# A change to a kernel

A Trainium2 kernel in Tile for eight cores. Each change is traced through the code before it is run; then its result is given, and at the end why.

## The inputs

From the reference program:

~~~python
D_MODEL = 1024
BATCH = 1
SEQ = 1024
DEPTH = 2
CHUNK = 64
NORM_EPS = 1e-6
A_HEAD_DIM = 64
A_WIDTH = D_MODEL // 2
A_HEADS = A_WIDTH // A_HEAD_DIM
A_DECAY_LORA = 64
A_ICLR_LORA = 64
A_VRES_LORA = 32
A_GATE_LORA = 128
A_GN_EPS = 64e-5
B_HEAD_DIM = 128
B_WIDTH = D_MODEL // 2
B_HEADS = B_WIDTH // B_HEAD_DIM
B_CONV = 4
EVEN_IN = 3 * A_WIDTH + 4 * B_WIDTH + 2 * B_HEADS
MIX_WIDTH = A_WIDTH + B_WIDTH
C_HEAD_DIM = 64
C_HEADS = D_MODEL // C_HEAD_DIM
C_WIDTH = C_HEADS * C_HEAD_DIM
C_WINDOW_CHUNKS = 8
C_MAX_REL = 256
D_FF = 4 * D_MODEL
PLE_DIM = 256
N_EVEN = (DEPTH + 1) // 2
N_ODD = DEPTH // 2
kernel_name = 'hybrid_rwkv7_gdn_chunkattn_trunk'
~~~

The reference program's inputs, by name, type and shape, before any split over the cores:

~~~text
x: bfloat16 [1, 1024, 1024]
p: bfloat16 [2, 1, 1024, 256]
norm_mix_g: bfloat16 [2, 1024]
norm_ffn_g: bfloat16 [2, 1024]
even_w_in: bfloat16 [1, 1024, 3592]
rwkv_mu_proj: bfloat16 [1, 3, 512]
rwkv_mu_lora: bfloat16 [1, 3, 1024]
rwkv_w0: bfloat16 [1, 512]
rwkv_w1: bfloat16 [1, 1024, 64]
rwkv_w2: bfloat16 [1, 64, 512]
rwkv_a0: bfloat16 [1, 512]
rwkv_a1: bfloat16 [1, 1024, 64]
rwkv_a2: bfloat16 [1, 64, 512]
rwkv_g1: bfloat16 [1, 1024, 128]
rwkv_g2: bfloat16 [1, 128, 512]
rwkv_k_k: bfloat16 [1, 512]
rwkv_k_a: bfloat16 [1, 512]
rwkv_r_k: bfloat16 [1, 8, 64]
rwkv_ln_g: bfloat16 [1, 512]
rwkv_ln_b: bfloat16 [1, 512]
rwkv_v_mu: bfloat16 [0, 1024]
rwkv_v0: bfloat16 [0, 512]
rwkv_v1: bfloat16 [0, 1024, 32]
rwkv_v2: bfloat16 [0, 32, 512]
gdn_conv_w: bfloat16 [1, 4, 1536]
gdn_a_log: bfloat16 [1, 4]
gdn_dt_bias: bfloat16 [1, 4]
gdn_norm_g: bfloat16 [1, 128]
even_w_out: bfloat16 [1, 1024, 1024]
attn_w_qkv: bfloat16 [1, 1024, 3072]
attn_q_g: bfloat16 [1, 64]
attn_k_g: bfloat16 [1, 64]
attn_rel_bias: bfloat16 [1, 16, 513]
attn_w_out: bfloat16 [1, 1024, 1024]
mlp_w1: bfloat16 [2, 1024, 4096]
mlp_w2: bfloat16 [2, 4096, 1024]
ple_w_proj: bfloat16 [2, 256, 1024]
ple_norm_g: bfloat16 [2, 1024]
ple_w_gate: bfloat16 [2, 1024, 1024]
~~~

## The kernel

This version passes the check below. Parts that the changes do not touch are left out, as marked.

~~~python
import math
import numpy as np
import concourse.bass as bass
from concourse import mybir
from concourse.kernels.custom_comms.operand import DstId, remote_transfer
from concourse.kernels.custom_comms.subchip_allgather import plan
from concourse.libnrt import PhysicalAddress, get_dma_mask_from_physical, logical_to_physical_core_id
AF = mybir.ActivationFunctionType
ALU = mybir.AluOpType
AX = mybir.AxisListType
BF = mybir.dt.bfloat16
FH = mybir.dt.float16
F32 = mybir.dt.float32
FR = mybir.dt.float32r
ALL = [list(range(8))]
MESH = ("core_a", "core_b", "hbm")
ET = mybir.EngineType
ENGS = {ET.PE, ET.Activation, ET.DVE, ET.Pool}
DEBUG = []
def input_shard_spec():
    return {
        "p": (None, None, MESH, None),
        "rwkv_mu_proj": (None, None, MESH),
        "rwkv_w0": (None, MESH), "rwkv_a0": (None, MESH),
        "rwkv_k_k": (None, MESH), "rwkv_k_a": (None, MESH),
        "rwkv_ln_g": (None, MESH), "rwkv_ln_b": (None, MESH),
        "rwkv_w2": (None, None, MESH), "rwkv_a2": (None, None, MESH), "rwkv_g2": (None, None, MESH),
        "rwkv_r_k": (None, MESH, None),
        "attn_rel_bias": (None, MESH, None),
    }
# ... lines 31 to 51 left out
class Emit:
    def __init__(self, tc, ins, outs):
        self.tc, self.nc, self.ins, self.outs = tc, tc.nc, ins, outs
    def dbg(self, name, ap):
        if name not in DEBUG:
            return
        nc = self.nc
        shp = list(ap.shape)
        d = nc.dram_tensor(name, shp, F32)
        t = self.dbgp.tile(shp, F32, name="dbg_" + name)
        nc.vector.tensor_copy(t[:], ap)
        nc.sync.dma_start(out=d[tuple(slice(None) for _ in shp)], in_=t[:])
    def pst(self, shape=(128, 512), dt=F32):
        if self.psx is not None:
            self.flip ^= 1
            if self.flip:
                return self.psx.tile(list(shape), dt, name="ps", tag="psx")
        return self.psp.tile(list(shape), dt, name="ps", tag="ps")
    def fill(self, ps, n, w=512):
        for _ in range(n):
            self.nc.tensor.matmul(ps[:, 0:w], self.id16, self.fillsrc[:, 0:w], start=True, stop=True)
    def piece(self, key, pool, gate=None):
        nc, ins = self.nc, self.ins
        nm, i, q = key
        t = pool.tile([128, 8, 1024], BF, name="wst", tag="wst")
# ... lines 77 to 85 left out
        elif nm == "wg":
            src = ins["ple_w_gate"][i].rearrange("(k p) n -> p k n", p=128)
        else:
            src = ins["attn_w_out"][0].rearrange("(k p) n -> p k n", p=128)
        nc.sync.dma_start(out=t[:], in_=src)
        return t
    def rms_rows(self, pool, x, gB, out, nm):
        nc = self.nc
        junk = pool.tile([128, 1024], BF, name="junk", tag="junk")
        ssq = pool.tile([128, 1], F32, name="ssq" + nm)
        nc.scalar.activation(junk[:], x, AF.Square, accum_out=ssq[:])
        rs = pool.tile([128, 1], F32, name="rs" + nm)
        nc.vector.tensor_scalar(rs[:], ssq[:], 1.0 / 1024, 1e-6, op0=ALU.mult, op1=ALU.add)
        nc.gpsimd.tensor_tensor(rs[:], rs[:], self.mhalf[:, 0:1], op=ALU.pow)
        nc.vector.scalar_tensor_tensor(out, x, rs[:, 0:1], gB, op0=ALU.mult, op1=ALU.mult)
    def transpose8(self, src, dst):
        nc = self.nc
        ps = self.pst((128, 1024), FH)
        for k in range(8):
            nc.tensor.transpose(ps[:, k * 128:(k + 1) * 128], src[:, k * 128:(k + 1) * 128], self.id16)
        d = dst.rearrange("p k t -> p (k t)")
        nc.vector.tensor_copy(d[:, 0:512], ps[:, 0:512])
        nc.scalar.activation(d[:, 512:1024], ps[:, 512:1024], AF.Copy)
    def setup(self):
        nc, ins, cp = self.nc, self.ins, self.cp
# ... lines 111 to 113 left out
        cf = cp.tile([128, f.shape[1]], F32, name="cf")
        ch = cp.tile([128, h.shape[1]], FH, name="ch")
# ... lines 116 to 118 left out
        s = lambda i: cf[:, i * 128:(i + 1) * 128]
        self.le32, self.gt32, self.cle, self.clt, self.cgt, self.oe, self.oo = [s(i) for i in range(7)]
        self.co2 = cf[:, 7 * 128:7 * 128 + 2]
        self.id16 = ch[:, 0:128]
# ... lines 123 to 126 left out
        self.blk16 = ch[:, o:o + 128]
        self.mask4 = ch[:, o + 128:o + 640]
        self.mhalf = cp.tile([128, 64], F32, name="mhalf")
        nc.vector.memset(self.mhalf[:], -0.5)
        self.phalf = cp.tile([128, 8], F32, name="phalf")
        nc.vector.memset(self.phalf[:], 0.5)
        self.ones_bf = cp.tile([128, 128], BF, name="ones_bf")
        nc.vector.memset(self.ones_bf[:], 1.0)
        self.id32r = cp.tile([128, 128], FR, name="id32r")
        self.le32r = cp.tile([128, 128], FR, name="le32r")
        self.cr = [cp.tile([128, 128], FR, name=f"cr{i}") for i in range(3)]
        self.co2r = cp.tile([128, 2], FR, name="co2r")
        self.bias = cp.tile([128, 4], F32, name="biasc")
        for i, v in enumerate((1e-6, math.log(0.5), math.log(0.5 * 128 ** -0.5), math.log(0.125))):
            nc.vector.memset(self.bias[:, i:i + 1], v)
    def bcast_row(self, pool, src, n, nm, eng=None):
        t = pool.tile([128, n], BF, name=nm)
        (eng or self.nc.gpsimd).dma_start(out=t[:], in_=src.to_broadcast([128, n]))
        return t
    def load_a(self, pa):
        nc, ins, pid = self.nc, self.ins, self.pid
        B, C1 = self.B, self.C1
        g0 = self.g0 = pa.tile([128, 8], BF, name="g0")
        mul = self.mul = pa.tile([128, 3, 8], BF, name="mul")
        mup = self.mup = pa.tile([128, 2], BF, name="mup")
        win = ins["even_w_in"][0].rearrange("(k p) n -> p k n", p=128)
        wA = self.wA = pa.tile([128, 8, 322], BF, name="wA")
        wB = self.wB = pa.tile([128, 8, 256], BF, name="wB")
        lw = self.lw = pa.tile([128, 8, 256], BF, name="lw")
# ... lines 156 to 158 left out
        for c in range(4):
            xt = pa.tile([128, 2, 1024], BF, name="xt", tag="xt", bufs=4)
            ld(out=xt[:], in_=x[c])
            self.xts.append(xt)
        with nc.allow_non_contiguous_dma("small"):
            nc.scalar.activation(self.bias[0:1, 0:1], self.bias[0:1, 0:1], AF.Copy)
            nc.scalar.dma_start(out=g0[:], in_=ins["norm_mix_g"][0:1, :].rearrange("o (k p) -> p (o k)", p=128))
            nc.gpsimd.memset(mup[64:128, 1:2], 0.0)
# ... lines 167 to 171 left out
            self.rb = [pa.tile([1, 513], BF, name=f"rb{h}") for h in range(2)]
# ... lines 173 to 184 left out
            cw = self.cw = C1.tile([128, 3, 4], BF, name="cw")
# ... lines 186 to 190 left out
            al = self.al = C1.tile([128, 2], BF, name="al")
# ... lines 192 to 195 left out
        wa2 = self.wa2 = B.tile([128, 128], BF, name="wa2")
# ... lines 197 to 199 left out
        g2 = self.g2 = B.tile([128, 64], BF, name="g2")
        ld(out=g2[:], in_=ins["rwkv_g2"][0])
        wa0 = self.wa0 = B.tile([1, 4, 128], BF, name="wa0")
# ... lines 203 to 208 left out
        self.ngB = B.tile([128, 64], BF, name="ngB")
        ld(out=self.ngB[:], in_=ins["gdn_norm_g"][0:1, bass.ds((pid % 2) * 64, 64)].to_broadcast([128, 64]))
    def rel_bias(self, P):
        nc = self.nc
        self.bm = [self.cp.tile([128, 640], BF, name=f"bm{h}") for h in range(2)]
        for h in range(2):
            rb = self.rb[h]
            rv = P.tile([1, 768], BF, name=f"rv{h}")
            nc.gpsimd.tensor_copy(rv[:, 0:383], rb[:, 512:513].to_broadcast([1, 383]))
            nc.gpsimd.tensor_copy(rv[:, 383:768], rb[:, 128:513][:, ::-1])
            sd = nc.dram_tensor(f"rvd{h}", [1, 768], BF)
            nc.sync.dma_start(out=sd[:, :], in_=rv[:])
            sk = nc.dram_tensor(f"rvs{h}", [128, 768], BF)
# ... lines 222 to 225 left out
    def fold(self, w, a, b, eng="v"):
        nc = self.nc
        w16 = w[:].bitcast(FH)
        for k in range(8):
            if eng[k % len(eng)] == "v":
                nc.vector.tensor_scalar(w16[:, k, a:b], w[:, k, a:b], self.g0[:, k:k + 1], None, op0=ALU.mult)
            else:
                nc.scalar.activation(w16[:, k, a:b], w[:, k, a:b], AF.Copy, scale=self.g32[:, k:k + 1])
    def front(self, pa, K, C, R):
        nc, tc, pid = self.nc, self.tc, self.pid
        B = self.B
        V, A, G = nc.vector, nc.scalar, nc.gpsimd
        z = [None] + [pa.tile([128, 1027], FH, name=f"z{i}") for i in (1, 2)]
        z3 = pa.tile([128, 1025], FH, name="z3")
        z4 = pa.tile([128, 1025], FH, name="z4")
        hT = self.hT = pa.tile([128, 8, 1026], FH, name="hT")
# ... lines 242 to 245 left out
        Bb = self.Bb = K.tile([128, 8, 2, 64], FH, name="Bb")
        Kb = self.Kb = K.tile([128, 8, 2, 64], FH, name="Kb")
        self.Kd = K.tile([128, 8, 2, 128], FH, name="Kd")
        ssq = pa.tile([128, 8], F32, name="ssq")
        rs = pa.tile([128, 8], F32, name="rs")
# ... lines 251 to 253 left out
        def square(c):
            junk = pa.tile([128, 1024], BF, name="junk", tag="junk", bufs=1)
            A.activation(junk[:], xt(c), AF.Square, accum_out=ssq[:, c:c + 1])
        def rsq(c):
            V.tensor_scalar(rs[:, c:c + 1], ssq[:, c:c + 1], 1.0 / 1024, 1e-6, op0=ALU.mult, op1=ALU.add)
            G.tensor_tensor(rs[:, c:c + 1], rs[:, c:c + 1], self.mhalf[:, 0:1], op=ALU.pow)
        def scale(c):
            hns[c] = pa.tile([128, 1024], FH, name="hn", tag="hn", bufs=2)
            V.tensor_scalar(hns[c][:], xt(c), rs[:, c:c + 1], None, op0=ALU.mult)
        def trans(c):
            ps = pss[c] = self.pst((128, 1024), FH)
            for k in range(8):
                nc.tensor.transpose(ps[:, k * 128:(k + 1) * 128], hns[c][:, k * 128:(k + 1) * 128], self.id16)
        def evac(c):
            V.tensor_copy(hT[:, :, 2 + c * 128:130 + c * 128], pss[c][:].rearrange("p (k t) -> p k t", k=8))
        def proj(w, off, n, hf, zt, pad):
            ps = self.pst()
            for k in range(8):
                nc.tensor.matmul(ps[0:n, :], w[:, k, off:off + n], hT[:, k, 2 + hf * 512:514 + hf * 512], start=(k == 0), stop=(k == 7))
            return lambda: A.activation(zt[0:n, pad + hf * 512:pad + hf * 512 + 512], ps[0:n, :], AF.Copy)
        self.g32 = pa.tile([128, 8], F32, name="g32")
        V.tensor_copy(self.g32[:], self.g0[:])
# ... lines 276 to 293 left out
        gmu = pa.tile([128, 3, 8], F32, name="gmu")
        gmv = pa.tile([128, 3, 8], F32, name="gmv")
# ... lines 296 to 298 left out
        la, lb = [pa.tile([128, 2, 1024], BF, name="xt", tag="xt", bufs=4)[:].bitcast(FH).rearrange("p a (b c) -> p (a b) c", c=256) for _ in range(2)]
# ... lines 300 to 302 left out
        ho = pa.tile([128, 8, 130], FH, name="ho")
# ... lines 304 to 310 left out
        mf = pa.tile([128, 4], F32, name="mf")
        V.tensor_copy(mf[:, 0:2], self.mup[:])
        V.tensor_scalar(mf[:, 2:4], self.mup[:], -1.0, 1.0, op0=ALU.mult, op1=ALU.add)
        dm = pa.tile([128, 4, 128], FH, name="dm")
# ... lines 315 to 319 left out
        self.rk = B.tile([128, 8, 128], FH, name="rk")
        self.vg = B.tile([128, 8, 128], FH, name="vg")
        def mix(j, h):
            zt, d = ((z3, self.rk), (z4, self.vg))[j]
            ps = self.pst()
            for i in range(4):
                t0 = (h * 4 + i) * 128
                nc.tensor.matmul(ps[:, i * 128:(i + 1) * 128], zt[:, t0 + 1:t0 + 129], dm[:, 2 + j, :], start=True, stop=False)
                nc.tensor.matmul(ps[:, i * 128:(i + 1) * 128], zt[:, t0:t0 + 128], dm[:, j, :], start=False, stop=True)
            V.tensor_copy(d[:, h * 4:h * 4 + 4, :].rearrange("p c t -> p (c t)"), ps[:])
        self.rel_bias(pa)
        pl = self.pst()
        for i in range(2):
            for w, o in ((la, 2), (lb, 1)):
                for k in range(8):
                    nc.tensor.matmul(pl[:, i * 128:(i + 1) * 128], w[:, k, i * 128:(i + 1) * 128], ho[:, k, o:o + 128], start=(o == 2 and k == 0), stop=(o == 1 and k == 7))
        hm = pa.tile([128, 256], FH, name="hm")
        A.activation(hm[0:64, 0:128], pl[0:64, 0:128], AF.Tanh)
        tg = pa.tile([128, 128], FH, name="tg")
# ... lines 339 to 341 left out
        hid = self.hid = B.tile([128, 8, 256], FH, name="hid")
# ... lines 343 to 351 left out
        def conv(i, hf):
            n = 64 if i == 2 else 128
            if hf == 0:
                s[i] = (C if i == 2 else pa).tile([n, 1024], FH, name=f"s{i}")
            st = s[i]
            ps = self.pst()
            for t in range(4):
                nc.tensor.matmul(ps[0:n, :], dg[0:n, i * 4 + t, 0:n], z[i][0:n, t + hf * 512:t + hf * 512 + 512], start=(t == 0), stop=(t == 3))
            th = pa.tile([128, 512], FH, name="thc", tag="thc", bufs=2)
            A.activation(th[0:n, :], ps[0:n, :], AF.Tanh, scale=0.5)
            V.scalar_tensor_tensor(st[:, hf * 512:hf * 512 + 512], th[0:n, :], 1.0, ps[0:n, :], op0=ALU.add, op1=ALU.mult)
        sqs = []
        def sumsq(i, hf):
            sq = pa.tile([128, 512], BF, name="gsq", tag="gsq", bufs=2)
            V.tensor_tensor(sq[:], s[i][:, hf * 512:hf * 512 + 512], s[i][:, hf * 512:hf * 512 + 512], op=ALU.mult)
            def mm():
                ps = self.pst()
                nc.tensor.matmul(ps[:], self.ones_bf[:], sq[:], start=True, stop=True)
                ln = self.lns[1 - i]
                A.activation(ln[:, hf, :], ps[:], AF.Ln, scale=0.25, bias=self.bias[:, 0:1])
            return mm
        r, k, v = self.rk[:, :, 0:64], self.rk[:, :, 64:128], self.vg[:, :, 0:64]
        self.V = v
# ... lines 375 to 377 left out
        t1 = R.tile([128, 8, 64], FH, name="t1")
        tt(t1[:], k, bc(self.kkB), ALU.mult)
        sq = R.tile([128, 8, 64], F32, name="sq", tag="f2", bufs=2)
        A.activation(sq[:], t1[:], AF.Square)
        ev[0]()
        rn = R.tile([128, 8], F32, name="rn")
# ... lines 384 to 389 left out
        kah = R.tile([128, 64], F32, name="kah")
        V.tensor_scalar(kah[:], self.kaB[:], 0.5, None, op0=ALU.mult)
        kam = R.tile([128, 64], F32, name="kam")
# ... lines 393 to 398 left out
        dg = pa.tile([128, 12, 128], FH, name="dg")
        cw32 = pa.tile([128, 12], F32, name="cw32")
        V.tensor_copy(cw32[:], self.cw[:].rearrange("p a b -> p (a b)"))
        for i in (1, 2):
            n = 64 if i == 2 else 128
            for t in range(4):
                V.tensor_scalar(dg[0:n, i * 4 + t, 0:n], self.id16[0:n, 0:n], cw32[0:n, i * 4 + t:i * 4 + t + 1], None, op0=ALU.mult)
        kk = R.tile([128, 8, 64], FH, name="kk")
# ... lines 407 to 420 left out
        sgw = R.tile([128, 8, 128], F32, name="sgw")
        for h in range(2):
            A.activation(sgw[:, h * 4:h * 4 + 4, :].rearrange("p c j -> p (c j)"), psw[h][:], AF.Tanh, scale=0.5)
        sg = R.tile([128, 8, 64], FR, name="sg")
# ... lines 425 to 434 left out
        aa = R.tile([128, 8, 64], FH, name="aa")
        V.tensor_scalar(aa[:], tha, 0.5, 0.5, op0=ALU.mult, op1=ALU.add)
        bb = self.bb = R.tile([128, 8, 64], FH, name="bb")
        tt(bb[:], kk[:], aa[:], ALU.mult)
        eG, eGn, eX, eS = [R.tile([128, 8, 64], F32, name=f"e{n}") for n in "GNXS"]
        A.activation(eX[:], v3(pe[1][:]), AF.Exp)
        A.activation(eGn[:], v3(pe[0][:]), AF.Exp, scale=-1.0)
        ba = B.tile([128, 8, 2], F32, name="ba")
# ... lines 443 to 449 left out
        al32 = C.tile([128, 2], F32, name="al32")
        V.tensor_copy(al32[:], self.al[:])
        y = C.tile([128, 8], F32, name="gy")
        V.tensor_scalar(y[:], ba[:, :, 1], al32[:, 1:2], None, op0=ALU.add)
        ny = C.tile([128, 8], F32, name="gny")
        V.scalar_tensor_tensor(ny[:], y[:], -1.0, y[:], op0=ALU.mult, op1=ALU.min)
        A.activation(eG[:], v3(pe[0][:]), AF.Exp)
        be = self.be = K.tile([128, 8], F32, name="be")
        A.activation(be[:], ba[:, :, 0], AF.Tanh, scale=0.5)
        A.activation(ny[:], ny[:], AF.Exp)
        ea = C.tile([128, 1], F32, name="gea")
        A.activation(ea[:], al32[:, 0:1], AF.Exp)
        A.activation(eS[:], v3(pe[2][:]), AF.Exp)
        D = self.D = K.tile([64, 16], F32, name="D")
        A.activation(D[:], psd[0:64, 0:16], AF.Exp)
        At = R.tile([128, 8, 64], FR, name="At")
        V.scalar_tensor_tensor(At[:], kk[:], -1.0, eX[:], op0=ALU.mult, op1=ALU.mult)
        Bt = R.tile([128, 8, 64], FR, name="Bt")
        tt(Bt[:], bb[:], eGn[:], ALU.mult)
        t2 = R.tile([128, 8, 64], F32, name="t2", tag="f2", bufs=2)
        tt(t2[:], tha, bc(kah), ALU.mult)
        tt(t2[:], t2[:], bc(kam), ALU.add)
        k2 = self.k2 = R.tile([128, 8, 64], FH, name="k2")
        tt(k2[:], t2[:], k, ALU.mult)
        Kt = R.tile([128, 8, 64], FR, name="Kt")
        tt(Kt[:], k2[:], eGn[:], ALU.mult)
        Rt = R.tile([128, 8, 64], FR, name="Rt")
        tt(Rt[:], r, eG[:], ALU.mult)
        self.tgate = B.tile([128, 8, 64], FH, name="tgate")
        A.activation(self.tgate[:], self.gate, AF.Tanh, scale=0.5)
        R16 = self.R16 = K.tile([64, 8, 128], FH, name="R16")
        A4 = K.tile([128, 8, 4, 128], FH, name="A4")
        self.ATr, self.Arb, Aak, self.Ark = [A4[:, :, i, :] for i in range(4)]
        BTs, pps = {}, {}
        def inner_t(c):
            pps[c] = ps = self.pst()
            for i, sx in enumerate((Bt, Kt, At, Rt)):
                nc.tensor.matmul(ps[0:64, i * 128:(i + 1) * 128], sx[:, c, :], self.id32r[:], start=True, stop=True)
            BTs[c] = R.tile([64, 512], FR, name="BT", tag="BT", bufs=4)
            if c % 2 and c > 2:
                V.tensor_copy(BTs[c][:], ps[0:64, :])
            else:
                A.activation(BTs[c][:], ps[0:64, :], AF.Copy)
        def inner_m(c):
            BT = BTs[c]
            G.tensor_copy(R16[:, c, :], BT[:, 384:512].bitcast(F32))
            pm = self.pst()
            nc.tensor.matmul(pm[:, 0:256], BT[:, 0:128], BT[:, 256:512], start=True, stop=True)
            nc.tensor.matmul(pm[:, 256:512], BT[:, 128:256], BT[:, 256:512], start=True, stop=True)
            V.tensor_tensor(A4[:, c].rearrange("p a t -> p (a t)"), pm[:], self.mask4, op=ALU.mult)
        conv(2, 0)
        conv(2, 1)
        self.gg = B.tile([128, 8, 64], FH, name="gg")
        A.activation(self.gg[:], v3(psg[:]), AF.Copy)
        self.lns = [pa.tile([128, 2, 1024], BF, name="xt", tag="xt", bufs=4)[:].bitcast(F32) for _ in range(2)]
        m1 = sumsq(1, 0)
# ... lines 506 to 512 left out
        nbe = self.nbe = K.tile([128, 8], F32, name="nbe")
        V.tensor_scalar(nbe[:], be[:], -1.0, None, op0=ALU.mult)
        V.tensor_scalar(ea[:], ea[:], -1.0, None, op0=ALU.mult)
        g = self.g = C.tile([128, 8], F32, name="gg_")
        V.scalar_tensor_tensor(g[:], y[:], 0.0, ny[:], op0=ALU.max, op1=ALU.add)
        V.tensor_scalar(g[:], g[:], ea[:, 0:1], None, op0=ALU.mult)
        inner_t(2)
# ... lines 520 to 522 left out
        qk = C.tile([128, 2, 1024], FH, name="qk")
        qn = pa.tile([128, 1024], FH, name="qn")
        self.qT, self.kT, self.s2 = qk[:, 0, :], qk[:, 1, :], s[2]
        def norm(i, hf):
            sl = slice(hf * 512, hf * 512 + 512)
            rr = pa.tile([128, 512], FH, name="thc", tag="thc", bufs=2)
            A.activation(rr[:], self.lns[1 - i][:, hf, :], AF.Exp, scale=-0.5, bias=self.bias[:, 1:2])
            V.tensor_tensor(qn[:, sl], s[i][:, sl], rr[:], op=ALU.mult)
# ... lines 531 to 545 left out
        inner_t(4)
        psE = self.pst()
        for i, m in enumerate((self.le32, self.gt32, self.oe, self.oo)):
            nc.tensor.matmul(psE[:, i * 8:(i + 1) * 8], m, g[:], start=True, stop=True)
        E = self.gE = K.tile([128, 32], F32, name="gE")
        A.activation(E[:], psE[:, 0:32], AF.Exp)
        Dm = self.Dm = C.tile([128, 8, 128], FH, name="Dm")
        def decay(h):
            psD = self.pst()
            for i in range(4):
                Gs = C.tile([128, 128], FR, name="Gs", tag="Gs", bufs=4)
                V.tensor_scalar(Gs[:], self.gt32, g[:, h * 4 + i:h * 4 + i + 1], None, op0=ALU.mult)
                nc.tensor.matmul(psD[:, i * 128:i * 128 + 128], Gs[:], self.le32r[:], start=True, stop=True)
            A.activation(Dm[:, h * 4:h * 4 + 4, :].rearrange("p c t -> p (c t)"), psD[:], AF.Exp)
        Ds = C.tile([128, 8, 128], FH, name="Ds")
        self.ATg = ATg = K.tile([128, 8, 128], FH, name="ATg")
        self.TTr, self.Tr = TTr, Tr = [K.tile([128, 8, 128], FH, name=f"inv{i}") for i in range(2)]
        def ds(h):
            for c in range(h * 4, h * 4 + 4):
                V.scalar_tensor_tensor(Ds[:, c, :], Dm[:, c, :], nbe[:, c:c + 1], self.lt16, op0=ALU.mult, op1=ALU.mult)
        def at_g(h):
            pk = self.pst()
            for i in range(4):
                t = slice((h * 4 + i) * 128, (h * 4 + i + 1) * 128)
                nc.tensor.matmul(pk[:, i * 128:(i + 1) * 128], self.kT[:, t], self.kT[:, t], start=True, stop=True)
            V.tensor_tensor(ATg[:, h * 4:h * 4 + 4, :], pk[:].rearrange("p (c t) -> p c t", c=4), Ds[:, h * 4:h * 4 + 4, :], op=ALU.mult)
        def start_r(h):
            cs = slice(h * 4, h * 4 + 4)
            self.inv_start(self.ATr[:, cs], TTr[:, cs], Tr[:, cs])
# ... lines 575 to 596 left out
        self.XR = XR = K.tile([128, 8, 128], FH, name="XR")
        G.tensor_copy(XR[:, :, 0:64], At[:].bitcast(F32))
        self.diagD = K.tile([64, 16, 64], F32, name="diagD")
        G.tensor_tensor(self.diagD[:], self.id16[0:64, 0:64].unsqueeze(1).to_broadcast([64, 16, 64]), D[:].unsqueeze(2).to_broadcast([64, 16, 64]), op=ALU.mult)
        bon = self.bon = B.tile([128, 8, 64], FH, name="bon")
        G.tensor_tensor(bon[:], r, k2[:], op=ALU.mult)
        ps = self.pst()
        for c in range(8):
            nc.tensor.matmul(ps[:, c * 64:(c + 1) * 64], Aak[:, c], v[:, c, :], start=True, stop=True)
        A.activation(XR[:, :, 64:128], ps[:].rearrange("p (c j) -> p c j", c=8), AF.Copy)
    def inv_start(self, AT, TT, T):
        nc = self.nc
        n = AT.shape[1]
        nc.vector.tensor_tensor(TT, AT, self.m1.unsqueeze(1).to_broadcast([128, n, 128]), op=ALU.mult)
        nc.vector.tensor_tensor(TT, TT, self.id16.unsqueeze(1).to_broadcast([128, n, 128]), op=ALU.add)
        ps = self.pst((128, 1024), FH)
        for c in range(n):
            nc.tensor.transpose(ps[:, c * 128:(c + 1) * 128], TT[:, c, :], self.id16)
        nc.scalar.activation(T.rearrange("p c t -> p (c t)"), ps[:, 0:n * 128], AF.Copy)
    def invert(self, I, AT, TT, T, o, act):
        nc = self.nc
        z0, z1 = [I[:, o + i, :].rearrange("p (c t) -> p c t", t=128) for i in range(2)]
        zs = [z0, z1, z0, z1, z0]
        for i, b in enumerate((2, 4, 8, 16, 32)):
            nb = 128 // (2 * b)
            Z = zs[i]
# ... lines 623 to 630 left out
            if b < 32:
                pb = self.pst()
                for c in range(8):
                    sl = slice(c * 64, (c + 1) * 64)
                    nc.tensor.matmul(pb[:, sl], TT[:, c, :], v4(Z, 0)[:, c], start=True, stop=False)
                    nc.tensor.matmul(pb[:, sl], self.id16, v4(T, 0)[:, c], start=False, stop=True)
                nc.scalar.activation(v4(T, 0), pv(pb), AF.Copy)
                yield None
            pa = self.pst()
# ... lines 640 to 644 left out
            if act:
                nc.scalar.activation(v4(TT, 1), pv(pa), AF.Copy)
            else:
                nc.vector.tensor_tensor(v4(TT, 1), v4(TT, 1), pv(pa), op=ALU.add)
            yield None
    def rwkv_mid(self, C, TT):
        nc = self.nc
        self.WU = WU = C.tile([128, 8, 128], FH, name="WU")
        for h in range(2):
            ps = self.pst()
            for c in range(4):
                nc.tensor.matmul(ps[:, c * 128:(c + 1) * 128], TT[:, h * 4 + c, :], self.XR[:, h * 4 + c, :], start=True, stop=True)
            nc.scalar.activation(WU[:, h * 4:h * 4 + 4, :].rearrange("p c t -> p (c t)"), ps[:], AF.Copy)
            yield
        self.MT = MT = C.tile([64, 16, 64], FH, name="MTr")
        self.QT = QT = C.tile([64, 8, 128], FH, name="QTr")
# ... lines 661 to 673 left out
        self.H = C.tile([64, 17, 64], FH, name="H")
        nc.vector.memset(self.H[:, 0, :], 0.0)
        self.Y = C.tile([128, 8, 64], FH, name="Y")
        self.junk = C.tile([128, 64], BF, name="junkc")
        self.Ysum = C.tile([128, 8], F32, name="Ysum")
        self.Ysq = C.tile([128, 8], F32, name="Ysq")
        yield
    def rwkv_step(self, ch):
# ... lines 682 to 684 left out
        H = self.H
# ... lines 686 to 692 left out
        if e == 0:
            self.py = self.psc.tile([128, 64], F32, name="py", tag="py", bufs=2)
# ... lines 695 to 697 left out
        if e == 1:
            nc.scalar.activation(self.Y[:, c, :], self.py[:], AF.Copy, accum_out=self.Ysum[:, c:c + 1])
            nc.scalar.activation(self.junk[:], self.py[:], AF.Square, accum_out=self.Ysq[:, c:c + 1])
    def post_prep(self, C):
        nc = self.nc
        B = self.B
# ... lines 704 to 707 left out
        bs = B.tile([128, 8], F32, name="bs")
        nc.vector.tensor_reduce(bs[:], bon[:], axis=AX.X, op=ALU.add)
        self.G1 = G1 = B.tile([128, 8, 64], FH, name="G1")
        nc.gpsimd.tensor_tensor(G1[:], self.gg[:], bc(self.lngB), op=ALU.mult)
        yield
        self.BV = bv = B.tile([128, 8, 64], FH, name="bv")
        nc.gpsimd.tensor_tensor(bv[:], self.V, bs[:].unsqueeze(2).to_broadcast([128, 8, 64]), op=ALU.mult)
        self.SG = sg = B.tile([128, 8, 64], F32, name="sgate")
        nc.vector.scalar_tensor_tensor(sg[:], self.tgate[:], 1.0, self.gate, op0=ALU.add, op1=ALU.mult)
        ng = B.tile([128, 64], F32, name="ngh")
# ... lines 718 to 725 left out
    def rwkv_out(self, C, h, dst):
# ... lines 727 to 729 left out
        mn = C.tile([128, 4], F32, name="gmn", tag="gmn", bufs=2)
        vr = C.tile([128, 4], F32, name="vr", tag="vr", bufs=2)
# ... lines 732 to 748 left out
    def gdn_rows(self, K, C):
        nc = self.nc
        qT, kT, E, Kd, Dm = self.qT, self.kT, self.gE, self.Kd, self.Dm
        self.qkT = qkT = K.tile([128, 8, 128], FH, name="qkT")
        p3 = lambda p, n: p[:, 0:8 * n].rearrange("p (c j) -> p c j", c=8)
        b3 = lambda a, n: a.unsqueeze(2).to_broadcast([128, 8, n])
        self.XG = XG = K.tile([128, 8, 192], FH, name="XG")
        Kr = C.tile([128, 8, 128], FH, name="Kr")
        pk = self.pst((128, 1024), FH)
        for c in range(8):
            t = slice(c * 128, (c + 1) * 128)
            nc.tensor.transpose(pk[:, t], kT[:, t], self.id16)
        nc.scalar.activation(Kr[:].rearrange("p c t -> p (c t)"), pk[:], AF.Copy)
        yield
        Eq = C.tile([128, 8], F32, name="Eq")
        nc.vector.tensor_scalar(Eq[:], E[:, 0:8], 128 ** -0.5, None, op0=ALU.mult)
        nE = C.tile([128, 8], F32, name="nE")
# ... lines 766 to 772 left out
        for c in range(8):
            nc.tensor.transpose(pv[:, c * 64:(c + 1) * 64], self.s2[:, c * 128:(c + 1) * 128], self.id16[0:64, 0:64])
        nc.scalar.activation(XG[:, :, 0:64], p3(pv, 64), AF.Copy, scale=0.5)
        yield
        pq = self.pst((128, 1024), FH)
        self.Qd = Qd = K.tile([128, 8, 128], FH, name="Qd")
# ... lines 779 to 781 left out
        for c in range(8):
            nc.scalar.activation(Qd[:, c, :], pq[:, c * 128:(c + 1) * 128], AF.Copy, scale=Eq[:, c:c + 1])
        yield
        nc.vector.tensor_tensor(Dm[:], Dm[:], self.le16.unsqueeze(1).to_broadcast([128, 8, 128]), op=ALU.mult)
# ... lines 786 to 792 left out
        self.dG = dG = K.tile([128, 16, 128], FH, name="dG")
# ... lines 794 to 796 left out
    def gdn_mid(self, C, TT):
        nc = self.nc
        self.UW = UW = C.tile([128, 8, 192], FH, name="UW")
        for h in range(4):
# ... lines 801 to 804 left out
            if h % 2:
                for i in range(2):
                    c = h * 2 + i
                    nc.scalar.activation(UW[:, c, :], ps[:, i * 192:(i + 1) * 192], AF.Copy, scale=self.be[:, c:c + 1])
                yield
            else:
                nc.vector.tensor_tensor(UW[:, h * 2:h * 2 + 2, :], ps[:, 0:384].rearrange("p (c j) -> p c j", c=2), self.be[:, h * 2:h * 2 + 2].unsqueeze(2).to_broadcast([128, 2, 192]), op=ALU.mult)
        self.MTg = MT = C.tile([128, 16, 128], FH, name="MTg")
        self.QTg = QT = C.tile([128, 8, 128], FH, name="QTg")
        self.S = C.tile([128, 17, 64], FH, name="S")
        nc.gpsimd.memset(self.S[:, 0, :], 0.0)
        for h in range(4):
# ... lines 817 to 822 left out
            if h % 2:
                nc.vector.tensor_copy(o, ps[:])
                yield
            else:
                nc.scalar.activation(o, ps[:], AF.Copy)
            if h % 2 == 0:
                q = h // 2
                ps = self.pst()
                for i in range(4):
                    c = q * 4 + i
                    nc.tensor.matmul(ps[:, i * 128:(i + 1) * 128], self.Qd[:, c, :], self.id16, start=True, stop=False)
                    nc.tensor.matmul(ps[:, i * 128:(i + 1) * 128], UW[:, c, 64:192], self.qkT[:, c, :], start=False, stop=True)
                nc.scalar.activation(QT[:, q * 4:q * 4 + 4, :].rearrange("p c t -> p (c t)"), ps[:], AF.Copy)
                yield
    def gdn_step(self, ch):
# ... lines 838 to 840 left out
        S, UW = self.S, self.UW
# ... lines 842 to 847 left out
        if e == 0:
            self.po = self.psc.tile([128, 64], F32, name="po", tag="po", bufs=2)
# ... lines 850 to 854 left out
    def rows_T(self, P, src, n, hT, ident, dt, nm):
        nc = self.nc
        ps = self.pst((128, 512), dt)
        for k in range(4):
            nc.tensor.transpose(ps[:, k * 128:(k + 1) * 128], src[:, k * 128:(k + 1) * 128], ident)
        nc.scalar.activation(hT[:, n * 4:n * 4 + 4, :].rearrange("p k t -> p (k t)"), ps[:], AF.Copy)
    def mix_ffn(self, P, F, xr, yT, y_mid, wo, gT, w1, w2, wg, pn, spare, out):
        nc = self.nc
        V, A = nc.vector, nc.scalar
        sl = [slice(n * 512, (n + 1) * 512) for n in range(2)]
        xb = P.tile([128, 1024], BF, name="hb", tag="hb")
        hT = P.tile([128, 8, 128], BF, name="hTb", tag="hTb")
        ssq = P.tile([128, 2], F32, name="fss", tag="fss")
        rs = self.frs = P.tile([128, 2], F32, name="frs", tag="frs")
        xp = F.tile([128, 1024], F32, name="xp")
        hid = F.tile([128, 32, 128], BF, name="hid", tag="hid")
# ... lines 871 to 877 left out
        for n in range(2):
# ... lines 879 to 885 left out
            if n == 0:
                pf = [self.pst(), self.pst()]
                for k in range(4):
                    for f in range(8):
                        nc.tensor.matmul(pf[f // 4][:, (f % 4) * 128:(f % 4) * 128 + 128], w1[0][:, k, f * 128:f * 128 + 128], hT[:, k, :], start=(k == 0 and f % 4 == 0), stop=False, skip_group_check=True)
            else:
                V.tensor_tensor(xr[:, sl[n]], xr[:, sl[n]], po[n][:], op=ALU.add)
        for n in range(2):
            junk = P.tile([128, 512], BF, name="junk", tag="junk", bufs=2)
# ... lines 895 to 898 left out
        for q in range(4):
            for half in range(2):
                if q == 0:
                    ps = pf[half]
                else:
                    ps = self.pst()
                for j in range(4):
                    f0 = half * 512 + j * 128
                    for k in range(4 if q == 0 else 0, 8):
                        nc.tensor.matmul(ps[:, j * 128:(j + 1) * 128], w1[q][:, k, f0:f0 + 128], hT[:, k, :], start=(q > 0 and k == 0), stop=(k == 7), skip_group_check=(q == 0))
                rl = F.tile([128, 512], BF, name="rl", tag="rl", bufs=2)
                A.activation(rl[:], ps[:], AF.Relu)
# ... lines 911 to 917 left out
        def second(part):
            for q, k, n in part:
                nc.tensor.matmul(po[n][:], hid[:, q * 8 + k, :], w2[q][:, k, sl[n]], start=(q == 0 and k == 0), stop=(q == 3 and k == 7))
        xh = P.tile([128, 1024], FH, name="hn", tag="hn")
        xT = P.tile([128, 8, 128], FH, name="hTf", tag="hTf")
        def cast(n):
            V.scalar_tensor_tensor(xh[:, sl[n]], po[n][:], rs[:, 0:1], xr[:, sl[n]], op0=ALU.mult, op1=ALU.add)
        def update(n):
            V.scalar_tensor_tensor(xr[:, sl[n]], po[n][:], rs[:, 0:1], xp[:, sl[n]], op0=ALU.mult, op1=ALU.add)
        def gate(m, n):
            for k in range(n * 4, n * 4 + 4):
                nc.tensor.matmul(pg[m][:], xT[:, k, :], wg[:, k, sl[m]], start=(k == 0), stop=(k == 7), skip_group_check=True)
# ... lines 930 to 942 left out
        for n in range(2):
            t = P.tile([128, 512], FH, name="plt", tag="plt", bufs=2)
# ... lines 945 to 948 left out
    def ple_load(self, i):
        nc, ins = self.nc, self.ins
        P = self.pp
        pt = P.tile([128, 256], BF, name=f"pt{i}")
        nc.sync.dma_start(out=pt[:], in_=ins["p"][i, 0])
        wp = P.tile([128, 2, 1024], BF, name=f"wp{i}")
        nc.sync.dma_start(out=wp[:], in_=ins["ple_w_proj"][i].rearrange("(k p) n -> p k n", p=128))
        pg = P.tile([128, 1024], BF, name=f"pg{i}")
        nc.sync.dma_start(out=pg[:], in_=ins["ple_norm_g"][i:i + 1, :].to_broadcast([128, 1024]))
        return pt, wp, pg
    def ple_pre(self, lds):
        nc = self.nc
        P = self.pp
        pht = P.tile([128, 512], FH, name="ph")
# ... lines 963 to 968 left out
        for i in range(2):
# ... lines 970 to 972 left out
            pT.append(P.tile([128, 256], FH, name=f"pT{i}"))
            nc.scalar.activation(pT[i][:], ps[:, 0:256], AF.Copy)
            yield
        self.pn = [self.lp.tile([128, 1024], FH, name=f"pn{i}") for i in range(2)]
        ssq = P.tile([128, 4], F32, name="pssq")
        rs = P.tile([128, 2], F32, name="prs")
        for i in range(2):
            pn = self.pn[i]
            for n in range(2):
# ... lines 982 to 984 left out
                for k in range(2):
                    nc.tensor.matmul(p2[:], pT[i][:, k * 128:(k + 1) * 128], lds[i][1][:, k, sl], start=(k == 0), stop=(k == 1))
                nc.scalar.activation(pn[:, sl], p2[:], AF.Copy)
                yield
                nc.scalar.activation(pht[:], pn[:, sl], AF.Square, accum_out=ssq[:, i * 2 + n:i * 2 + n + 1])
# ... lines 990 to 995 left out
        for i in range(2):
            for n in range(2):
                sl = slice(n * 512, (n + 1) * 512)
                pn = self.pn[i]
                nc.scalar.activation(pn[:, sl], pn[:, sl], AF.Copy, scale=rs[:, i:i + 1])
                yield
                nc.gpsimd.tensor_tensor(pn[:, sl], pn[:, sl], lds[i][2][:, sl], op=ALU.mult)
                yield
    def attn_load(self):
        nc, ins, pid, cp, P = self.nc, self.ins, self.pid, self.lp, self.pp
        self.wa = cp.tile([128, 8, 384], BF, name="wa16")
# ... lines 1007 to 1009 left out
        self.g1 = P.tile([128, 8], BF, name="g1a")
        self.qgb = P.tile([128, 2], BF, name="qgb")
# ... lines 1012 to 1016 left out
    def attn_weights(self):
        nc, cp, P = self.nc, self.lp, self.pp
        self.wa16 = self.wa[:].bitcast(FH)
        for k in range(8):
            nc.vector.tensor_scalar(self.wa16[:, k, :], self.wa[:, k, :], self.g1[:, k:k + 1], None, op0=ALU.mult)
        self.qkg = cp.tile([128, 2], F32, name="qkg")
        nc.vector.tensor_copy(self.qkg[:], self.qgb[:])
    def attention(self, P, hall, sall, dst):
        nc = self.nc
        with self.tc.manual_schedule(engines={ET.PE, ET.Activation, ET.DVE}):
            kT = P.tile([128, 1024], FH, name="akT")
            qTs = [P.tile([128, 1024], FH, name=f"aqT{h}") for h in range(2)]
            for h in range(2):
                nc.gpsimd.memset(qTs[h][64 - h * 64:128 - h * 64, :], 0.0)
            V = P.tile([128, 8, 128], FH, name="aV")
            pq = {(i, hf): self.pst() for hf in range(2) for i in (1, 0)}
            pv = self.psa.tile([128, 1024], F32, name="sc", tag="sc")
            rr = [P.tile([128, 1024], F32, name=f"arr{i}") for i in range(2)]
            sqs = {}
            def passes(i, hf, kh):
                for k in range(kh * 4, kh * 4 + 4):
                    nc.tensor.matmul(pq[i, hf][:], self.wa16[:, k, i * 128:(i + 1) * 128], hall[kh][:, hf * 4:hf * 4 + 4, k % 4, :], start=(k == 0), stop=(k == 7), skip_group_check=True)
                if kh:
                    sqs[i, hf] = P.tile([128, 512], BF, name="asq", tag="asq", bufs=4)
                    nc.scalar.activation(sqs[i, hf][:], pq[i, hf][:], AF.Square)
            def vpass(kh, bs=range(8)):
                for b in bs:
                    for k in range(kh * 4, kh * 4 + 4):
                        nc.tensor.matmul(pv[:, b * 128:(b + 1) * 128], hall[kh][:, b, k % 4, :], self.wa16[:, k, 256:384], start=(k == 0 and b % 4 == 0), stop=(k == 7), skip_group_check=True)
            eb = P.tile([128, 8, 128], BF, name="eb")
            nc.vector.tensor_scalar(eb[:], sall[:, :, 1:2].to_broadcast([128, 8, 128]), 64e-6, None, op0=ALU.mult)
            p2 = self.psa.tile([128, 1024], F32, name="sc", tag="sc")
            warm = P.tile([1, 2], F32, name="lnwarm")
            nc.scalar.activation(warm[:], self.bias[0:1, 0:2], AF.Ln, scale=0.0, bias=1.0)
            def sum0():
                for b in range(8):
                    nc.tensor.matmul(p2[:, b * 128:(b + 1) * 128], eb[:, b, :], self.idbf[:], start=(b % 4 == 0), stop=False, skip_group_check=True)
            def sums(i):
                for hf in range(2):
                    nc.tensor.matmul(p2[:, hf * 512:hf * 512 + 512], self.blkbf[:], sqs[i, hf][:], start=False, stop=True, skip_group_check=True)
                nc.scalar.activation(rr[i][:], p2[:], AF.Ln, scale=1.0 / 64)
# ... lines 1058 to 1069 left out
            def v_rows(h):
                nc.vector.tensor_tensor(V[:, h * 4:h * 4 + 4, :], pv[:, h * 512:h * 512 + 512].rearrange("p (b d) -> p b d", b=4), sall[:, h * 4:h * 4 + 4, 0:1].to_broadcast([128, 4, 128]), op=ALU.mult)
# ... lines 1072 to 1074 left out
            self.fill(self.psa.tile([128, 1024], F32, name="sc", tag="sc"), 8)
            def finish(hf):
                sl = slice(hf * 512, hf * 512 + 512)
                for i in (1, 0):
                    if i == 0:
                        nc.scalar.activation(rr[i][:, sl], rr[i][:, sl], AF.Exp, scale=-0.5, bias=self.bias[:, 3:4])
                    else:
                        nc.scalar.activation(rr[i][:, sl], rr[i][:, sl], AF.Exp, scale=-0.5)
                    for r, o in ((slice(0, 128), kT),) if i else ((slice(0, 64), qTs[0]), (slice(64, 128), qTs[1])):
                        nc.vector.scalar_tensor_tensor(o[r, sl], pq[i, hf][r, :], self.qkg[r, i:i + 1], rr[i][r, sl], op0=ALU.mult, op1=ALU.mult)
            finish(0)
            v_rows(1)
        self.tc.no_sync_barrier()
        for b in range(8):
# ... lines 1089 to 1091 left out
            for h in range(2):
                r = slice(h * 64, h * 64 + 64)
                ps = self.psa.tile([128, 1024], F32, name="sc", tag="sc")
# ... lines 1095 to 1098 left out
                mx = P.tile([128, 1], F32, name="mx", tag="mx", bufs=4)
                nc.vector.tensor_reduce(mx[:], ps[:, 0:nk], axis=AX.X, op=ALU.max, negate=True)
                pr = P.tile([128, 640], FH, name="pr", tag="pr", bufs=3)
                sm = P.tile([128, 1], F32, name="sm", tag="sm", bufs=4)
# ... lines 1103 to 1107 left out
                pts = P.tile([128, 640], FH, name="pts", tag="pts", bufs=3)
                nc.vector.tensor_copy(pts[:, 0:nk], pt[:, 0:nk])
                po = self.pst()
                for j in range(nk // 128):
                    nc.tensor.matmul(po[:, 0:64], pts[:, j * 128:(j + 1) * 128], V[:, k0 + j, r], start=(j == 0), stop=(j == nk // 128 - 1))
                nc.scalar.activation(dst[:, b, r], po[:, 0:64], AF.Copy, scale=sm[:, 0:1])
                if b == 1 and h == 0:
                    finish(1)
    def run(self):
# ... lines 1117 to 1119 left out
        with ExitStack() as st:
# ... lines 1121 to 1124 left out
            self.idbf = cp.tile([128, 128], BF, name="idbf")
            self.blkbf = cp.tile([128, 128], BF, name="blkbf")
            self.setup()
            with ExitStack() as sL, ExitStack() as sx:
                self.psx = sx.enter_context(tc.psum_pool(name="psx", bufs=4))
                self.B = B = sL.enter_context(tc.sbuf_pool(name="B", bufs=1))
                K = sL.enter_context(tc.sbuf_pool(name="K", bufs=1))
# ... lines 1132 to 1135 left out
                a2a = lp.tile([128, 8, 132], FH, name="a2a")
                a2r = lp.tile([128, 8, 132], FH, name="a2r")
                xr = lp.tile([128, 1024], F32, name="xr")
# ... lines 1139 to 1142 left out
                C = sL.enter_context(tc.sbuf_pool(name="C", bufs=1, reuse_waits="tile"))
                sI = ExitStack()
                wI = sI.enter_context(tc.sbuf_pool(name="wI", bufs=1, side="right", reuse_waits="tile"))
                I = wI.tile([128, 8, 1024], BF, name="I", tag="wst")[:].bitcast(FH)
                sP = ExitStack()
                self.pp = sP.enter_context(tc.sbuf_pool(name="pp", bufs=1, side="right", reuse_waits="tile"))
                xb = self.pp.tile([128, 1024], BF, name="xb")
# ... lines 1150 to 1152 left out
                gf = lp.tile([128, 2, 8], BF, name="gf")
# ... lines 1154 to 1158 left out
                with tc.manual_schedule(engines=ENGS):
# ... lines 1160 to 1166 left out
                    def rw():
                        yield from self.invert(I, self.ATr, self.TTr[:], self.Tr[:], 0, True)
                        yield from self.rwkv_mid(C, self.TTr[:])
                        yield from self.rwkv_steps(C, a2a[:, :, 0:64])
                    def gd():
                        TT, T = [I[:, i, :].rearrange("p (c t) -> p c t", t=128) for i in (4, 5)]
                        self.inv_start(self.ATg[:], TT, T)
                        yield
                        yield from self.invert(I, self.ATg, TT, T, 2, False)
                        yield from self.gdn_mid(C, TT)
                        yield from self.gdn_steps()
                    def ple():
                        for _ in range(9):
                            yield
                        yield from self.ple_pre(ld)
                        nc.scalar.activation(xr[:], xb[:], AF.Copy)
                        nc.scalar.activation(self.idbf[:], self.id16, AF.Copy)
                        nc.scalar.activation(self.blkbf[:], self.blk16, AF.Copy)
                    def other():
                        for _ in range(3):
                            yield
                        yield from self.gdn_rows(K, C1)
                        yield from self.post_prep(C1)
# ... lines 1190 to 1197 left out
            with tc.sbuf_pool(name="wst2", bufs=4, reuse_waits="tile") as wB, tc.sbuf_pool(name="P", bufs=1, reuse_waits="tile") as P, tc.psum_pool(name="psa", bufs=2, reuse_waits="tile") as self.psa:
# ... lines 1199 to 1202 left out
                yT = P.tile([128, 8, 128], FH, name="yT", tag="yT")
                def y_T(h):
                    ps = self.pst((128, 512), FH)
                    for r in range(8):
                        k, e = divmod(r, 2)
                        nc.tensor.transpose(ps[e * 64:e * 64 + 64, k * 128:(k + 1) * 128], a2r[:, r, h * 64:h * 64 + 64], self.id16)
                    nc.scalar.activation(yT[:, h * 4:h * 4 + 4, :].rearrange("p k t -> p (k t)"), ps[:], AF.Copy)
                y_T(0)
                s4 = P.tile([128, 4], F32, name="s4")
# ... lines 1212 to 1219 left out
                sq = P.tile([128, 2], F32, name="ssql1")
                hmine = P.tile([128, 8, 128], FH, name="yT", tag="yT")
                x16 = P.tile([128, 1024], FH, name="hn", tag="hn")
                mine = P.tile([128, 2], F32, name="mine")
                sc = P.tile([128, 2], F32, name="sc2")
                ths = []
                def out0(n, sl, th):
# ... lines 1227 to 1233 left out
                    if n == 1:
                        for i, (sl, th) in enumerate(ths):
                            nc.vector.scalar_tensor_tensor(xr[:, sl], th[:], sc[:, 1:2], xr[:, sl], op0=ALU.mult, op1=ALU.add)
                            junk = P.tile([128, 512], BF, name="junk", tag="junk", bufs=2)
# ... lines 1238 to 1241 left out
                def spare0():
                    self.attn_weights()
                    nc.gpsimd.tensor_tensor(sc[:, 0:1], self.frs[:, 0:1], self.phalf[:, 0:1], op=ALU.pow)
                    nc.gpsimd.tensor_tensor(sc[:, 1:2], self.frs[:, 0:1], self.mhalf[:, 0:1], op=ALU.pow)
# ... lines 1246 to 1251 left out
                with tc.sbuf_pool(name="At", bufs=1, reuse_waits="tile") as A:
                    hall = [A.tile([128, 8, 4, 128], FH, name=f"hall{i}") for i in range(2)]
                    sall = A.tile([128, 8, 2], F32, name="sall")
# ... lines 1255 to 1266 left out
                    oat = P.tile([128, 8, 128], FH, name="yT", tag="yT")
                    self.attention(A, hall, sall, oat)
                    self.fill(self.pst(), 8)
                    orc = P.tile([128, 8, 128], FH, name="hn", tag="hn")
# ... lines 1271 to 1275 left out
                    yT2 = P.tile([128, 8, 128], FH, name="yT", tag="yT")
# ... lines 1277 to 1279 left out
                with tc.sbuf_pool(name="F1", bufs=1, reuse_waits="tile") as F:
                    od = self.outs[0][0].rearrange("(r p) d -> p r d", p=128)
                    xo = [P.tile([128, 512], BF, name=f"xo{n}") for n in range(2)]
                    xall = [F.tile([128, 8, 512], BF, name=f"xall{n}") for n in range(2)]
                    for t in xall:
                        nc.gpsimd.memset(t[:], 0.0)
                    def out1(n, sl, th):
                        nc.vector.tensor_tensor(th[:], th[:], self.pn[1][:, sl], op=ALU.mult)
                        nc.vector.tensor_tensor(xo[n][:], xr[:, sl], th[:], op=ALU.add)
# ... lines 1289 to 1304 left out
    def tr_blocks(self, a2r, yT):
        nc = self.nc
        ps = self.pst((128, 1024), FH)
        for k in range(8):
            nc.tensor.transpose(ps[:, k * 128:(k + 1) * 128], a2r[:, k, 0:128], self.id16)
        d = yT[:].rearrange("p k t -> p (k t)")
        nc.vector.tensor_copy(d[:, 0:512], ps[:, 0:512])
        nc.scalar.activation(d[:, 512:1024], ps[:, 512:1024], AF.Copy)
    def rwkv_steps(self, C, dst):
        out = iter(())
        for ch in range(16):
            self.rwkv_step(ch)
            yield
            next(out, None)
            if ch % 8 == 7:
                out = self.rwkv_out(C, ch // 8, dst)
                next(out)
        yield from out
    def gdn_steps(self):
        for ch in range(16):
            self.gdn_step(ch)
            yield
    @staticmethod
    def chain_of(first, *rest):
        yield from first
        for r in rest:
            yield from r()
    @staticmethod
    def drain(gens):
        last = [None] * len(gens)
        live = list(range(len(gens)))
        while live:
            for i in list(live):
                try:
                    last[i] = next(gens[i])
                except StopIteration:
                    live.remove(i)
        return last
def kernel(tc, ins, outs):
    Emit(tc, ins, outs).run()
~~~

## The check

Each version is built for the chip and then run in the instruction-level simulator with its race detector on. The run must end, and the outputs must be finite and agree with the reference within bounds. A version can fail by a data race, a semaphore race, a deadlock, NaN or inf, wrong values, a read of memory that it has not written, or a refusal by the build. The simulator fills memory that was never written with NaN and refuses most reads of bytes that still belong to an earlier tile. Tile gives a tile its slot at its first write; tiles of one tag take their slots in the order in which the code first writes them, while other ready work may be reordered; a deadlock over slots is found when the kernel is built.

## Change 1, to the kernel above

~~~diff
--- before.py
+++ after.py
@@ -486,7 +486,7 @@
             for i, sx in enumerate((Bt, Kt, At, Rt)):
                 nc.tensor.matmul(ps[0:64, i * 128:(i + 1) * 128], sx[:, c, :], self.id32r[:], start=True, stop=True)
             BTs[c] = R.tile([64, 512], FR, name="BT", tag="BT", bufs=4)
-            if c % 2 and c > 2:
+            if c == 3:
                 V.tensor_copy(BTs[c][:], ps[0:64, :])
             else:
                 A.activation(BTs[c][:], ps[0:64, :], AF.Copy)
@@ -496,7 +496,12 @@
             pm = self.pst()
             nc.tensor.matmul(pm[:, 0:256], BT[:, 0:128], BT[:, 256:512], start=True, stop=True)
             nc.tensor.matmul(pm[:, 256:512], BT[:, 128:256], BT[:, 256:512], start=True, stop=True)
-            V.tensor_tensor(A4[:, c].rearrange("p a t -> p (a t)"), pm[:], self.mask4, op=ALU.mult)
+            a4 = A4[:, c].rearrange("p a t -> p (a t)")
+            if c in (4,):
+                A.activation(a4, pm[:], AF.Copy)
+                G.tensor_tensor(a4, a4, self.mask4, op=ALU.mult)
+            else:
+                V.tensor_tensor(a4, pm[:], self.mask4, op=ALU.mult)
         conv(2, 0)
         conv(2, 1)
         self.gg = B.tile([128, 8, 64], FH, name="gg")
@@ -516,6 +521,9 @@
         g = self.g = C.tile([128, 8], F32, name="gg_")
         V.scalar_tensor_tensor(g[:], y[:], 0.0, ny[:], op0=ALU.max, op1=ALU.add)
         V.tensor_scalar(g[:], g[:], ea[:, 0:1], None, op0=ALU.mult)
+        Gss = [pa.tile([128, 128], FR, name=f"Gs{c}") for c in range(8)]
+        for c in range(4):
+            G.tensor_scalar(Gss[c][:], self.gt32, g[:, c:c + 1], None, op0=ALU.mult)
         inner_t(2)
         inner_m(0)
         inner_t(3)
@@ -543,6 +551,8 @@
             cc.wait_inc(recv, 16, acquire=[qk[:]])
             cc.wait_inc(passed, inc, acquire=[qk[:]])
         inner_m(2)
+        for c in range(4, 8):
+            G.tensor_scalar(Gss[c][:], self.gt32, g[:, c:c + 1], None, op0=ALU.mult)
         inner_t(4)
         psE = self.pst()
         for i, m in enumerate((self.le32, self.gt32, self.oe, self.oo)):
@@ -553,8 +563,7 @@
         def decay(h):
             psD = self.pst()
             for i in range(4):
-                Gs = C.tile([128, 128], FR, name="Gs", tag="Gs", bufs=4)
-                V.tensor_scalar(Gs[:], self.gt32, g[:, h * 4 + i:h * 4 + i + 1], None, op0=ALU.mult)
+                Gs = Gss[h * 4 + i]
                 nc.tensor.matmul(psD[:, i * 128:i * 128 + 128], Gs[:], self.le32r[:], start=True, stop=True)
             A.activation(Dm[:, h * 4:h * 4 + 4, :].rearrange("p c t -> p (c t)"), psD[:], AF.Exp)
         Ds = C.tile([128, 8, 128], FH, name="Ds")
~~~

### Trace

1. The hunks, in the order of the diff.
 - `inner_t`: the copy from `ps[0:64, :]` to `BTs[c]` runs on VectorE only for `c == 3`; chunks 5 and 7 move to ScalarE. Tag "BT", four slots.
 - `inner_m`: for `c == 4` the bank `pm` goes unmasked to `A4[:, 4]` (fp16) by ScalarE, and GpSimd multiplies it in place by `mask4`.
 - After `g`: eight pool-`pa` tiles `Gs0`..`Gs7`, [128,128] FR; GpSimd writes 0 to 3.
 - After `inner_m(2)`: GpSimd writes 4 to 7.
 - `decay`: the rotating `Gs` of pool C (four slots) and its VectorE write go; the matmul takes `Gss[h * 4 + i]`.

2. `inner_t`. Under the old test `c % 2 and c > 2`, chunks 3, 5 and 7 were on VectorE; under the new one only 3 is. Trip c=0 uses ScalarE as before, c=3 uses VectorE as before, and c=5 and c=7 run `A.activation(BTs[c][:], ps[0:64, :], AF.Copy)`. The source is 64 partitions by 512 fp32, one PSUM bank, and the target is FR in SBUF. The Trainium skill's PSUM page gives ScalarE PSUM reads of any dtype at element alignment. The value written is the same. Order against the matmuls is a tracked tile dependency. This closes.

3. Could the four "BT" slots now form a cycle? Chunk c=4 takes the slot of c=0, freed by the GpSimd copy and two matmuls of `inner_m(0)`. The printed order is `inner_t(2)`, `inner_m(0)`, `inner_t(3)`, ..., `inner_m(2)`, `inner_t(4)`, so `inner_m(0)` precedes `inner_t(4)` in code. For c=5 the slot is that of c=1; the placement of its calls is among left-out lines, but the diff does not move any call. Only the engine of the first write differs, and that writer waits on readers of earlier chunks. No new wait leads back to it.

4. `inner_m`, legality. For c=0 and c=7 the else branch is the old VectorE line with `a4` as a name for the same view. For c=4, ScalarE reads PSUM `pm` [128,512] fp32 and writes 512 fp16 elements in SBUF. GpSimd then has both inputs and its output in SBUF: `a4` in `A4` of pool K, and `self.mask4 = ch[:, o + 128:o + 640]`, 512 fp16 columns of `ch`. The skill forbids GpSimd PSUM operands; here there is none. Shapes agree at [128,512]. Output equals first input element for element, so the in-place form is well defined.

5. Ordering for c=4. The ScalarE write and the GpSimd read are on one tile, as are the GpSimd write and later readers such as `Aak[:, c]`, `self.Arb` and `self.ATr[:, cs]` in `start_r`. Tile tracks them through the tile's accesses, so the semaphores are generated. Does a reader see the unmasked state? Each reader follows `inner_m(4)` in code only if its call does; those calls are partly in lines 575 to 596, left out. The old code required the same precedence for c=4, since `A4[:, 4]` had its only write there. With that precedence a reader's dependency is on the last writer, GpSimd. The view `self.mask4` is set in `setup`, before `front`.

6. Values for c=4. The old line multiplied fp32 PSUM by the mask and rounded to fp16 afterwards. The new one rounds the unmasked products to fp16 first. Does a masked-away product exceed 65504? Then fp16 would hold inf and inf times 0 would be NaN. The operands: `Bt` is `bb * eGn` with `eGn = exp(-pe[0])`, and `At` is `-kk * eX`. On the kept side the exponents cancel to a decay. On the dropped side, a late source against an early target, the factor is exp of the accumulated log decay. Its length is at most the cumulative range of the matrices in `cr`, which come from left-out lines. If a chunk of 64 is summed without centring, overflow needs a mean log decay of about 11/63, or 0.18 per step, lowered further by `kk`, `bb` and the dot product.

7. Whether it is reached depends on `rwkv_w0`, the scale inside `cr` and the drawn inputs, none of which is printed. The Tanh with scale 0.5 in `sgw` shows a sigmoid gate, so a decay near the middle of the sigmoid could overflow, while a strongly negative `w0` keeps the factor small. The FR dtype of `Bt`, `Kt` and `BT` allows a wide range but does not show that one occurs. This stays open as the one serious risk, with NaN as its form. Where it does not overflow, fp16 rounding before or after a 0/1 mask gives the same kept values; `mask4`'s contents are in left-out lines.

8. `Gss` writes. `G.tensor_scalar(Gss[c][:], self.gt32, g[:, c:c + 1], None, op0=ALU.mult)`: `gt32` is SBUF fp32 [128,128], the scalar is an SBUF [128,1] fp32 column, and the output is SBUF FR as before. `g` is last written by the VectorE multiply by `ea[:, 0:1]`, directly above. Trips c=0, 3 and then 4, 7 cover all eight columns. Consecutive GpSimd writes go to different tiles; the warning that Q7 cores are not ordered between Pool instructions concerns reads of other cores' partitions, and these are partition-local.

9. `decay` reads. h=0 takes `Gss[0..3]`, h=1 takes `Gss[4..7]`: exactly the columns of the old `h * 4 + i`. All eight writes precede the definition of `decay` in code, hence every call. The old four-slot rotation disappears with its waits; each new tile has its own name and one slot, is written once and never reused, so nothing needs those waits. Pool `pa` is a parameter of `front` and still allocates in `norm`, so it is live; the close of the pool lies outside the printed lines.

10. Space. `pa` grows by 8 × 512 = 4096 bytes per partition and C shrinks by 4 × 512 = 2048, a net 2 KiB. The total cannot be formed from the printed tiles because many are left out, so no refusal can be shown.

11. Neighbours on the queues. GpSimd also runs the `R16` copies, and the second group of four sits after `inner_m(2)`, near `cc.wait_inc(..., acquire=[qk[:]])`. The new instructions do not touch `qk`, and the printed code adds no increment or clear.

12. Weighing. Races, semaphores, slots and operand rules close on the printed lines. The riskiest new access is the ScalarE write of unmasked `pm` to fp16 `a4`; its order closes by the GpSimd multiply on the same tile, but its range rests on unseen inputs. NaN is the leading alternative, a space refusal a distant second. The forecast is a pass, held with modest confidence.

Verdict before the run: it passes the check (chance of passing: 60 in 100).

### Result

The version produced NaN or inf.

~~~text
concourse.bass_interp.WorkerFailure: Worker process crashed during simulation: 1 (exit code 1), 2 (exit code 1), 3 (exit code 1), 4 (exit code 1), 5 (exit code 1), 6 (exit code 1), 7 (exit code 1)
Worker 1 raised bass_rust.NonfiniteError: A4_737 has 3969 nonfinite elements, 6.05621337890625%
(The other workers' errors are in this exception's `raised`, and on stderr.)
~~~

## Trying a fix

Steps 6 and 7 found this fault. A4_737 is the tile `A4`; 3969 elements at 6.05621337890625% make 65536, the [128,512] unmasked fp16 copy for `c == 4`. The intermediate must stay fp32 until GpSimd has applied `mask4`.

~~~diff
--- before.py
+++ after.py
@@ -499,6 +499,7 @@
             a4 = A4[:, c].rearrange("p a t -> p (a t)")
             if c in (4,):
-                A.activation(a4, pm[:], AF.Copy)
-                G.tensor_tensor(a4, a4, self.mask4, op=ALU.mult)
+                pc = R.tile([128, 512], F32, name="pc", tag="f2", bufs=2)
+                A.activation(pc[:], pm[:], AF.Copy)
+                G.tensor_tensor(a4, pc[:], self.mask4, op=ALU.mult)
             else:
                 V.tensor_tensor(a4, pm[:], self.mask4, op=ALU.mult)
~~~

The old VectorE line gave finite results from the same fp32 bank, so an fp32 copy holds the dropped products and the mask zeroes them before the fp16 rounding. Tag "f2" already has two 2 KiB slots, whose printed tiles `sq` and `t2` are written earlier, so no space is added and no wait back is visible. The failed run stopped at `A4`, so a race behind the new `Gss` writes could still show. Chance of passing: 88 in 100.

The patched version passed the check.

The run confirms that an fp32 copy masked before the fp16 store ends the nonfinite values, and that the new `Gss` writes and the reused "f2" tag pass beside it; the patched version was not run on a chip. It cures the fault and keeps the ScalarE and GpSimd split. Only the in-place form goes, and the copy now waits for an "f2" slot. Other uses of "f2" may stand in left-out lines; the passing build shows that no deadlock over its slots arises. "must stay fp32" is too strong: a wider-range bf16 tile could also avoid overflow, with coarser rounding.

## Why change 1 failed

The deciding rule is arithmetic on the code: a store to fp16 turns a large enough product beyond 65504 into inf, and inf times 0 is NaN, so a mask applied afterwards cannot remove it.

Before the change, the VectorE line multiplied the fp32 bank by `mask4` and rounded only the masked product. The contents of `mask4` are in left-out lines; that it holds 0 at the overflowing elements is inferred from the passing versions. If the ScalarE store gives inf on a chip as well, NaN enters `A4[:, 4]` there; the message does not say which of its four blocks is hit.

The trace in hindsight. Steps 6 and 7 reached the fault and left it open. Step 7 gave FR little weight, saying that it "allows a wide range but does not show that one occurs", and step 12 then forecast a pass, which was false. That forecast rested on the unproved assumption that dropped products stay small.

The printed code leaned the other way. `AF.Exp` is taken with opposite signs on the two sides, the operands and `BT` are kept in FR, and the old line applied `mask4` before the fp16 store. The passing kernel showed only that kept products fit fp16. The exact decay scale is not needed to see that the edit removes this protection.

Step 6's figure of 0.18 per step also assumed a span of 63 steps, although `pm` pairs 128 rows with 128 columns and the treatment of blocks was not established. Its "lowered further by `kk`, `bb` and the dot product" is not shown either: factors below 1, such as `aa` inside `bb`, shrink a product and so raise the decay that overflow needs.

Step 4's legality and step 5's ordering hold, and step 10's net growth of 2 KiB is right. The patched version adds nothing to it if "f2" keeps its two slots. The trace named no second fault, and the last run showed none.

To carry over. When a mask multiply is moved after a store to fp16, check the range of the elements that the mask drops, above all where operands carry exponentials of opposite sign: an inf there survives multiplication by 0 as NaN.
